# A change to a kernel

A Trainium2 kernel in Tile. Each change is traced through the code before it is run; then its result is given, and at the end why.

## The inputs

From the reference program:

~~~python
D_MODEL = 1024
BATCH = 1
SEQ = 512
DEPTH = 1
PLE_DIM = 256
ML_HEADS = 4
ML_DQK = 128
ML_DV = 256
ML_CONV = 4
ML_CHUNK = 64
SW_Q_HEADS = 16
SW_KV_HEADS = 4
SW_HEAD_DIM = 64
SW_WINDOW = 128
D_FF = 4 * D_MODEL
EPS = 1e-6
ML_QK_W = ML_HEADS * ML_DQK
ML_V_W = ML_HEADS * ML_DV
SW_Q_W = SW_Q_HEADS * SW_HEAD_DIM
SW_KV_W = SW_KV_HEADS * SW_HEAD_DIM
SPLIT_SIZES = (2 * ML_QK_W, ML_V_W, ML_V_W, 2 * ML_HEADS, SW_Q_W, SW_KV_W, SW_KV_W, D_MODEL, D_MODEL)
N_IN = sum(SPLIT_SIZES)
kernel_name = "hybrid_mlstm_swa_sink_parallel_block"
_drawn_inputs = setup_inputs
def setup_inputs(seed: int = 0) -> dict:
    key = jax.random.key(seed)
    ks = jax.random.split(key, 20)
    f32 = jnp.float32
    nrm = lambda k, shape, s: jax.random.normal(k, shape, f32) * s
    gain = lambda k, shape: 1.0 + 0.05 * jax.random.normal(k, shape, f32)
    b_if = jnp.concatenate([
        0.1 * jax.random.normal(ks[3], (DEPTH, ML_HEADS), f32),
        3.0 + 0.5 * jax.random.normal(ks[4], (DEPTH, ML_HEADS), f32),
    ], axis=-1)
    return {
        "x": jax.random.normal(ks[0], (BATCH, SEQ, D_MODEL), f32),
        "p": jax.random.normal(ks[1], (DEPTH, BATCH, SEQ, PLE_DIM), f32),
        "norm_mix_g": gain(ks[2], (DEPTH, D_MODEL)),
        "w_in": nrm(ks[5], (DEPTH, D_MODEL, N_IN), D_MODEL ** -0.5),
        "conv_qk": nrm(ks[6], (DEPTH, ML_CONV, 2 * ML_QK_W), ML_CONV ** -0.5),
        "b_if": b_if,
        "mlstm_norm_g": gain(ks[7], (DEPTH, ML_V_W)),
        "sinks": nrm(ks[8], (DEPTH, SW_Q_HEADS), 0.5),
        "w_branch_a": nrm(ks[9], (DEPTH, ML_V_W, D_MODEL), ML_V_W ** -0.5),
        "w_branch_b": nrm(ks[10], (DEPTH, SW_Q_W, D_MODEL), SW_Q_W ** -0.5),
        "w_out": nrm(ks[11], (DEPTH, D_MODEL, D_MODEL), D_MODEL ** -0.5),
        "norm_mlp_g": gain(ks[12], (DEPTH, D_MODEL)),
        "w_up": nrm(ks[13], (DEPTH, D_MODEL, D_FF), D_MODEL ** -0.5),
        "w_down": nrm(ks[14], (DEPTH, D_FF, D_MODEL), D_FF ** -0.5),
        "norm_ple_g": gain(ks[15], (DEPTH, D_MODEL)),
        "w_ple_gate": nrm(ks[16], (DEPTH, D_MODEL, D_MODEL), D_MODEL ** -0.5),
        "w_ple_proj": nrm(ks[17], (DEPTH, PLE_DIM, D_MODEL), PLE_DIM ** -0.5),
        "final_norm_g": gain(ks[18], (D_MODEL,)),
    }
def setup_inputs(seed=0):
    import zlib
    import numpy as np
    out = dict(_drawn_inputs(seed))
    spreads = {}
    factors = {'mlstm_norm_g': 3.946, 'sinks': 24.968, 'norm_ple_g': 26.211}
    for name, (base, spread) in spreads.items():
        noise = np.random.default_rng([zlib.crc32(name.encode()), seed]).standard_normal(out[name].shape)
        drawn = base * np.exp(spread * noise) if base else spread * noise
        out[name] = __import__('jax').numpy.asarray(drawn.astype(out[name].dtype))
    for name, factor in factors.items():
        out[name] = (out[name] * factor).astype(out[name].dtype)
    return out
~~~

## The kernel

This version passes the check below.

~~~python
from contextlib import ExitStack
import numpy as np
import concourse.bass as bass
import concourse.tile as tile
from concourse import mybir
from concourse._compat import with_exitstack
from concourse.masks import make_identity
F32 = mybir.dt.float32
F32R = mybir.dt.float32r
AF = mybir.ActivationFunctionType
ALU = mybir.AluOpType
AX = mybir.AxisListType
P = 128
S = 512
D = 1024
NT = S // P
KT = D // P
EPS = 1e-6
NEG = -1e30
NH = 4
DV = 256
DFF = 4096
PLE = 256
NACT = 36
WB = 4
WRB = 4
LOOK = 2
LMB = 4
LMW = 1088
@with_exitstack
def block_kernel(
    ctx: ExitStack,
    tc: tile.TileContext,
    x: bass.AP,
    p: bass.AP,
    w_qkml: bass.AP,
    w_vml: bass.AP,
    w_o: bass.AP,
    w_vsif: bass.AP,
    w_qsw: bass.AP,
    w_ksw: bass.AP,
    w_ga: bass.AP,
    w_gb: bass.AP,
    w_a: bass.AP,
    w_b: bass.AP,
    w_out: bass.AP,
    w_up: bass.AP,
    w_down: bass.AP,
    w_pg: bass.AP,
    w_pp: bass.AP,
    g_mix: bass.AP,
    g_ml: bass.AP,
    g_mlp: bass.AP,
    g_ple: bass.AP,
    g_fin: bass.AP,
    conv: bass.AP,
    b_if: bass.AP,
    sinks: bass.AP,
    out: bass.AP,
):
    nc = tc.nc
    V, A, G, T = nc.vector, nc.scalar, nc.gpsimd, nc.tensor
    def pool(stack, name, **kw):
        return stack.enter_context(tc.tile_pool(name=name, bufs=1, reuse_waits="tile", **kw))
    PSUM = bass.MemoryType.PSUM
    st_s, st_a, st_p = ctx.enter_context(ExitStack()), ctx.enter_context(ExitStack()), ctx.enter_context(ExitStack())
    cp = pool(ctx, "cp")
    wp = pool(ctx, "wp")
    bp = pool(ctx, "bp")
    ap = pool(st_a, "ap")
    c1 = pool(st_s, "c1", side="right")
    sp = pool(st_s, "sp", side="right")
    pp = pool(st_p, "pp", space=PSUM)
    n_names = [0]
    def nm(s):
        n_names[0] += 1
        return f"{s}_{n_names[0]}"
    def ps_g():
        return pp.tile([P, 512], F32, tag="g", bufs=2, name=nm("psg"))
    def ps_t():
        return pp.tile([P, 512], F32, tag="t", bufs=2, name=nm("pst"))
    def ps_a():
        return pp.tile([P, 1024], F32, tag="a", bufs=2, name=nm("psa"))
    def four_a():
        a0, a1 = ps_a(), ps_a()
        return [a0[:, :512], a0[:, 512:], a1[:, :512], a1[:, 512:]]
    def act_f(n="f"):
        return ap.tile([P, 512], F32, tag="act", bufs=NACT, name=nm(n))
    def act_r(n="r"):
        return ap.tile([P, 512], F32R, tag="act", bufs=NACT, name=nm(n))
    def act_hl(n="s"):
        return [act_r(n), act_r(n)]
    def big_hl(n):
        hl = [bp.tile([P, KT, 512], F32R, tag="big", bufs=2, name=nm(n)) for _ in range(2)]
        return hl, [[t[:, k, :] for t in hl] for k in range(KT)]
    def tk(n):
        return sp.tile([P, NH * (DV + 2)], F32, tag="tk", bufs=4, name=nm(n))
    def tok_scratch(n="lm"):
        return sp.tile([P, LMW], F32, tag="lm", bufs=LMB, name=nm(n))[:, :D]
    def head_values():
        t = sp.tile([P, LMW], F32R, tag="lm", bufs=LMB, name=nm("vh"))[:, : NT * (DV + 2)]
        return t.rearrange("p (s d) -> p s d", s=NT)
    def small(n, w, bufs=4):
        return cp.tile([P, w], F32, tag=f"{n}{w}", bufs=bufs, name=nm(n))
    def r32(t):
        return t.bitcast(F32)
    def split(dst, src, scale=None):
        if scale is None:
            done = A.copy(dst[0], src)
            V.tensor_sub(dst[1], src, r32(dst[0]))
            return done.ins
        else:
            A.activation(dst[0], src, AF.Copy, scale=scale)
            V.scalar_tensor_tensor(dst[1], src, scale, r32(dst[0]), ALU.mult, ALU.subtract)
    def load_raw(src, n):
        raw = wp.tile([P, 1024], F32, tag="wr", bufs=WRB, name=nm("wr"))
        nc.sync.dma_start(out=raw[:, :n], in_=src)
        return raw
    def load_w(src, n, dims, raw=None):
        if raw is None:
            raw = load_raw(src, n)
        parts = [wp.tile([P, 1024], F32R, tag=t, bufs=WB, name=nm(t))[:, :n] for t in ("wh", "wl")]
        split(parts, raw[:, :n])
        return [q.rearrange("p (k c) -> p k c", k=dims) for q in parts]
    def pairs(a, b):
        return [(a[0], b[0]), (a[0], b[1]), (a[1], b[0])]
    last_mm = [None]
    def chain(ps, ops, first, last, parts=False):
        for i, (l, r) in enumerate(ops):
            last_mm[0] = T.matmul(ps, l, r, start=first and i == 0, stop=last and i == len(ops) - 1, skip_group_check=parts)
    def quads(src, tags):
        t = []
        for i in range(len(tags)):
            if tags[i] == "wr":
                raw = wp.tile([P, 1024], F32, tag="wr", bufs=WRB, name=nm("wr"))[:, :1024]
            else:
                raw = tok_scratch("wq") if tags[i] == "lm" else sp.tile([P, 1024], F32, tag=tags[i], bufs=2, name=nm("wq"))
            nc.sync.dma_start(out=raw, in_=src[i])
            t.append(raw)
        return t
    def mm_T(ps, w, acts, first=True, last=True):
        ops = []
        for k in range(len(acts)):
            ops += pairs([q[:, k, :] for q in w], acts[k])
        chain(ps, ops, first, last)
    def mm_tok(ps, w, acts, m, first=True, last=True):
        ops = []
        for k in range(len(acts)):
            ops += pairs([q[:, m * P : (m + 1) * P] for q in acts[k]], [q[:, k, :] for q in w])
        chain(ps, ops, first, last)
    nc.scalar.preload_act_table_set("sqrt_and_others")
    ident = cp.tile([P, P], F32, name="ident")
    make_identity(nc, ident)
    ones = cp.tile([P, P], F32, name="ones")
    V.memset(ones, 1.0)
    eps_t = cp.tile([P, 1], F32, name="eps_t")
    V.memset(eps_t, EPS)
    zeros4 = c1.tile([4, P], F32, name="zeros4")
    V.memset(zeros4, 0.0)
    band = c1.tile([P, 2 * P], F32, name="band")
    G.memset(band, 0.0)
    G.affine_select(out=band, in_=band, pattern=[[1, 2 * P]], compare_op=ALU.is_gt, fill=NEG, base=0, channel_multiplier=-1)
    G.affine_select(out=band, in_=band, pattern=[[-1, 2 * P]], compare_op=ALU.is_ge, fill=NEG, base=P, channel_multiplier=1)
    tri = c1.tile([P, P], F32, name="tri")
    G.memset(tri, 0.0)
    G.affine_select(out=tri, in_=tri, pattern=[[1, P]], compare_op=ALU.is_ge, fill=NEG, base=0, channel_multiplier=-1)
    def cols(src, n, name, pool=cp):
        t = pool.tile([P, n], F32, name=name)
        nc.sync.dma_start(out=t, in_=src)
        return t
    xt = [tk("xt")[:, :D] for _ in range(NT)]
    def load_x(m, n=1):
        for c in range(n):
            o = slice(c * D // n, (c + 1) * D // n)
            nc.sync.dma_start(out=xt[m][:, o], in_=x[m * P : (m + 1) * P, o])
    grow = tok_scratch("grow")
    V.memset(grow, 0.0)
    nc.sync.dma_start(out=grow[:1, :], in_=g_mix)
    load_x(0, 2)
    vsif = [(0, 3), (3, 3), (6, 2)]
    wv = [load_raw(w_vsif[0, :, k0 * 264 : (k0 + n) * 264], n * 264) for k0, n in vsif]
    load_x(1)
    load_x(2)
    load_x(3)
    bif = c1.tile([P, 8], F32, name="bif")
    nc.sync.dma_start(out=bif, in_=b_if.broadcast_to([P, 8]))
    idle = ps_a()
    def stir(n):
        for i in range(n):
            tc.keep_in_program_order(T.matmul(idle[:, :P], ones, ones, start=True, stop=True))
    stir(9)
    gmix = ps_a()
    for c in range(2):
        T.matmul(gmix[:, c * 512 : (c + 1) * 512], ones, grow[:, c * 512 : (c + 1) * 512], start=True, stop=True)
    stir(4)
    def rstd_of(ss, n):
        w = ss.shape[1]
        sd = small("sd", w)
        A.activation(sd, ss, AF.Sqrt, bias=eps_t, scale=1.0 / n)
        rs = small("rs", w, 5)
        V.reciprocal(rs, sd)
        return rs
    xns = []
    def norm(m):
        xn = tok_scratch("xn")
        ss = small("ss", 1)
        A.activation(xn, xt[m], AF.Square, accum_out=ss)
        rs = rstd_of(ss, D)
        for c in range(2):
            o = slice(c * 512, (c + 1) * 512)
            V.scalar_tensor_tensor(xn[:, o], xt[m][:, o], rs, gmix[:, o], ALU.mult, ALU.mult)
        xns.append(xn)
    vs = []
    gt = c1.tile([P, NT, 8], F32, name="gt")
    h2, hT = big_hl("h")
    hf = []
    def turn(m):
        wide = ps_a() if m == NT - 1 else None
        for kq in range(2):
            ps = wide[:, kq * 512 : (kq + 1) * 512] if wide is not None else ps_t()
            for k in range(4):
                T.transpose(ps[:, k * P : (k + 1) * P], xns[m][:, kq * 512 + k * P : kq * 512 + (k + 1) * P], ident)
            done = split(
                [t[:, 4 * kq : 4 * kq + 4, m * P : (m + 1) * P] for t in h2],
                ps.rearrange("p (k c) -> p k c", k=4),
            )
        return done
    def values(m):
        ps = ps_g()
        for (k0, n), w in zip(vsif, wv):
            mm_tok(ps[:, :264], w, hT[k0 : k0 + n], m, first=k0 == 0, last=k0 == 6)
        t = sp.tile([P, 256], F32, tag="vs", bufs=4, name=nm("vs"))
        A.copy(t, ps[:, :256])
        vs.append(t)
        return V.tensor_add(gt[:, m, :], ps[:, 256:264], bif)
    norm(0)
    turn(0)
    wv = [load_w(None, n * 264, n, raw) for (_, n), raw in zip(vsif, wv)]
    norm(1)
    values(0)
    norm(2)
    turned = turn(1)
    with tc.issue_after(turned):
        norm(3)
    values(1)
    turn(2)
    turn(3)
    values(2)
    gate_in = values(3)
    def proj_T(wd, i, bank=ps_g):
        ps = bank()
        mm_T(ps, load_w(wd[i], KT * P, KT), hT)
        return ps
    HALF = [slice(0, 64), slice(64, 128)]
    keys = []
    for i in range(2):
        ps = proj_T(w_ksw, i, ps_t)
        keys.append(act_hl("kk"))
        split(keys[i], ps)
    gml = cols(g_ml, KT, "gml", c1)
    gmlp = cols(g_mlp, KT, "gmlp")
    gple = cols(g_ple, KT, "gple")
    cw = cols(conv, KT * 4, "cw", c1)
    sink = c1.tile([P, 16], F32, name="sink")
    nc.sync.dma_start(out=sink, in_=sinks.broadcast_to([P, 16]))
    dp = pool(ctx, "dp", space=bass.MemoryType.DRAM)
    god = [dp.tile([P, 2, 512], F32, name=nm("god")) for _ in range(4)]
    obanks = []
    def o_bank(i):
        if i in (0, 1, 6, 7):
            return ps_g()
        if i == 2:
            obanks.extend(four_a())
        return obanks[i - 2]
    def o_proj(i):
        ps = proj_T(w_o, i, lambda: o_bank(i))
        t = act_f("sgo")
        A.activation(t, ps, AF.Sigmoid)
        nc.gpsimd.dma_start(out=god[i // 2][:, i % 2, :], in_=t)
    pgi, pgf = ps_t(), ps_t()
    for m in range(NT):
        T.transpose(pgi[:4, m * P : (m + 1) * P], gt[:, m, :4], ident)
        T.transpose(pgf[:4, m * P : (m + 1) * P], gt[:, m, 4:], ident)
    ig = act_f("ig")[:4, :]
    fg = act_f("fg")[:4, :]
    V.tensor_copy(ig, pgi[:4, :])
    V.tensor_copy(fg, pgf[:4, :])
    lf = act_f("lf")[:4, :]
    V.scalar_tensor_tensor(lf, fg, -1.0, fg, ALU.mult, ALU.max)
    A.activation(lf, lf, AF.Exp, scale=-1.0)
    A.activation(lf, lf, AF.Ln, bias=1.0)
    V.scalar_tensor_tensor(lf, fg, 0.0, lf, ALU.min, ALU.subtract)
    mst = act_f("mst")[:4, :]
    V.tensor_tensor_scan(mst, lf, ig, 0.0, ALU.add, ALU.max)
    fl = act_f("fl")[:4, :]
    for c in range(NT):
        V.tensor_tensor_scan(fl[:, c * P : (c + 1) * P], lf[:, c * P : (c + 1) * P], zeros4, 0.0, ALU.add, ALU.add)
    rr = act_f("rr")[:4, :]
    V.tensor_sub(rr, fl, mst)
    rrd = dp.tile([4, 512], F32, name="rrd")
    nc.gpsimd.dma_start(out=rrd, in_=rr)
    gg = [act_f("gg")[:4, :] for _ in range(NT)]
    for t in range(NT):
        sl = slice(t * P, (t + 1) * P)
        V.tensor_sub(gg[t][:, sl], ig[:, sl], fl[:, sl])
        if t:
            V.tensor_scalar_add(gg[t][:, : t * P], gg[t - 1][:, : t * P], fl[:, t * P - 1 : t * P])
    em = act_f("em")[:4, :]
    A.activation(em, mst, AF.Exp, scale=-1.0)
    o_proj(0)
    o_proj(1)
    def h_part(tok, par):
        o = 0 if tok == 2 else 256
        return [[t[:, 2 * k + par - 1, o : o + 256] for t in h2] for k in range(4)]
    def hf_part(tok, par):
        return [hf[t + (2 if tok == 1 else 0)].rearrange("p (k two) c -> p k two c", two=2)[:, :, par - 1, :] for t in range(2)]
    with tc.issue_after(gate_in.ins):
        for m in range(NT):
            hf.append(tk("hf")[:, :D].rearrange("p (k c) -> p k c", k=KT))
            hi, lo = [r32(t[:, :, m * P : (m + 1) * P]) for t in h2]
            V.tensor_add(hf[m], hi, lo)
    A11, A12, A22 = h_part(1, 1), h_part(1, 2), h_part(2, 2)
    def h_sum(name, a, b, op):
        t = sp.tile([P, 4, 256], F32, tag="pT", bufs=2, name=nm(name))
        halves = [t[:, :, :P], t[:, :, P:]]
        for i in range(2):
            V.tensor_tensor(halves[i], a[i], b[i], op)
        return t, halves
    def h_split(t):
        f = []
        for kh in range(2):
            hl = [q.rearrange("p (k c) -> p k c", k=2) for q in act_hl("hS")]
            split(hl, t[:, 2 * kh : 2 * kh + 2, :])
            f += [[q[:, k, :] for q in hl] for k in range(2)]
        return f
    s1, s1h = h_sum("s1", hf_part(2, 1), hf_part(2, 2), ALU.add)
    s2, s2h = h_sum("s2", s1h, hf_part(1, 1), ALU.subtract)
    S2 = h_split(s2)
    S1 = h_split(s1)
    s4, _ = h_sum("s4", hf_part(1, 2), s2h, ALU.subtract)
    s3, _ = h_sum("s3", hf_part(1, 1), hf_part(2, 1), ALU.subtract)
    S3 = h_split(s3)
    S4 = h_split(s4)
    for i in range(2, 5):
        o_proj(i)
    pgc = ps_t()
    with tc.issue_after(last_mm[0].ins):
        for t in range(NT):
            for s in range(t + 1):
                c = (t * NT + s) * 4
                T.transpose(pgc[:, c : c + 4], gg[t][:, s * P : (s + 1) * P], ident[:4, :4])
            c = (NT * NT + t) * 4
            T.transpose(pgc[:, c : c + 4], em[:, t * P : (t + 1) * P], ident[:4, :4])
    gc = c1.tile([P, NT * NT + NT, 4], F32, name="gc")
    for t in range(NT):
        V.tensor_copy(gc[:, t * NT : t * NT + t + 1, :], pgc[:, t * NT * 4 : (t * NT + t + 1) * 4].rearrange("p (a b) -> p a b", b=4))
    V.tensor_copy(gc[:, NT * NT :, :], pgc[:, NT * NT * 4 : (NT * NT + NT) * 4].rearrange("p (a b) -> p a b", b=4))
    for i in range(5, 8):
        o_proj(i)
    vm = []
    for m in range(NT):
        t = tk("vm").rearrange("p (h d) -> p h d", h=NH)
        G.memset(t[:, :, DV:], 1.0)
        vm.append(t)
    def seven(form, prod, X, Y, Z, b, post):
        b11, b12, b21, b22 = b
        n = range(len(b11))
        for i in n:
            prod(X, A11, form(b11[i]), i, True)
        post("p1", X)
        for i in n:
            V.tensor_sub(b12[i], b22[i], b12[i])
            V.tensor_add(b11[i], b12[i], b11[i])
        for i in n:
            prod(X, A12, form(b21[i]), i, False, True)
        post("c11", X)
        for i in n:
            V.tensor_sub(b21[i], b21[i], b11[i])
            prod(Z, S2, form(b11[i]), i, True)
            V.tensor_sub(b11[i], b22[i], b11[i])
        post("t21", Z)
        for i in n:
            prod(Z, S1, form(b11[i]), i, False)
        post("t22", Z)
        for i in n:
            prod(Y, S3, form(b12[i]), i, True)
        post("c22", Y)
        for i in n:
            prod(Z, S4, form(b22[i]), i, False, True)
        post("c12", Z)
        for i in n:
            prod(Y, A22, form(b21[i]), i, False, True)
        post("c21", Y)
    def vml():
        raws = quads(w_vml, ["wr", "wr", "lm", "lm", "wr", "wr", "lm", "lm"])
        a, b = ps_a(), ps_a()
        X, Y, Z = [a[:, :512], a[:, 512:]], [b[:, :512], b[:, 512:]], [ps_g(), ps_g()]
        keep = {}
        def prod(ps, f, w, kh, first, last=False):
            for t in range(2):
                ops = []
                for k in range(2):
                    ops += pairs([h[:, t * P : (t + 1) * P] for h in f[2 * kh + k]], [h[:, k, :] for h in w])
                chain(ps[t], ops, first and kh == 0, last and kh == 1, True)
        def post(what, ps):
            for t in range(2):
                if what[0] == "c":
                    half, nh = int(what[1]), int(what[2]) - 1
                    o = vm[t + (2 if half == 1 else 0)][:, 2 * nh : 2 * nh + 2, :DV]
                    src = ps[t].rearrange("p (h d) -> p h d", h=2)
                if what == "p1":
                    keep["p1", t] = act_f("p1")
                    A.copy(keep["p1", t], ps[t])
                elif what == "c11":
                    A.copy(o, src)
                elif what[0] == "t":
                    keep[what, t] = act_f(what)
                    V.tensor_add(keep[what, t], ps[t], keep["p1", t])
                else:
                    k = keep["p1" if what == "c12" else "t" + what[1:], t]
                    V.tensor_add(o, src, k.rearrange("p (h d) -> p h d", h=2))
        seven(lambda r: load_w(None, 1024, 2, r), prod, X, Y, Z, [raws[2 * i : 2 * i + 2] for i in range(4)], post)
    vml()
    def gate_proj(wd):
        out_d = [None] * 4
        for j in range(2):
            raws = quads(wd[4 * j : 4 * j + 4], ["wr"] * 4 if j == 0 else ["pT"] * 2 + ["wr"] * 2)
            a, b = ps_a(), ps_a()
            two = lambda t: t.rearrange("p (n c) -> p n c", n=2)[:, :, :256]
            X, Y, Z = two(a), two(b), [ps_g()[:, :256], ps_g()[:, :256]]
            keep = {}
            res = [tok_scratch("gr").rearrange("p (n c) -> p n c", n=2) for _ in range(2)]
            def prod(ps, f, w, _, first, last=False):
                for t in range(2):
                    ops = []
                    for k in range(4):
                        ops += pairs([h[:, k, t * P : (t + 1) * P] for h in w], f[k])
                    chain(ps[:, t, :] if ps is not Z else ps[t], ops, first, last, True)
            def add(o, ps, k):
                if ps is Z:
                    for t in range(2):
                        V.tensor_add(o[:, t, :], ps[t], k[:, t, :])
                else:
                    V.tensor_add(o, ps, k)
            def post(what, ps):
                new = lambda: act_f(what).rearrange("p (n c) -> p n c", n=2)
                if what == "p1":
                    keep["p1"] = new()
                    A.copy(keep["p1"], ps)
                elif what[0] == "t":
                    keep[what] = new()
                    add(keep[what], ps, keep["p1"])
                else:
                    half, nh = int(what[1]), int(what[2]) - 1
                    o = res[nh][:, :, 256:] if half == 1 else res[nh][:, :, :256]
                    if what != "c11":
                        k = keep["p1" if what == "c12" else "t" + what[1:]]
                        add(k, ps, k)
                        ps = k
                    A.activation(o, ps, AF.Sigmoid)
            seven(lambda r: load_w(None, 1024, 4, r), prod, X, Y, Z, [raws[i : i + 1] for i in range(4)], post)
            for nh in range(2):
                d = dp.tile([P, 2, 512], F32, name=nm("gd"))
                nc.gpsimd.dma_start(out=d, in_=res[nh])
                out_d[2 * nh + j] = d
        return out_d
    loaded = {}
    def gate_of(put, i):
        if i % 2 == 0:
            loaded[0] = sp.tile([P, 2, 512], F32, tag="pT", bufs=2, name=nm("gl"))
            nc.sync.dma_start(out=loaded[0], in_=put[i // 2])
        return loaded[0][:, i % 2, :]
    gbd = gate_proj(w_gb)
    gad = gate_proj(w_ga)
    qs = {}
    def q_proj(i):
        ps = proj_T(w_qsw, i)
        qs[i] = act_hl("qs")
        split(qs[i], ps)
    for i in range(2):
        q_proj(i)
    qk = [None] * 8
    def qk_proj(i):
        ps = proj_T(w_qkml, i)
        acc = act_f("acc")
        A.activation(acc, ps, AF.Copy, scale=cw[:, i * 4 + 3 : i * 4 + 4])
        for s in range(1, 4):
            V.scalar_tensor_tensor(
                acc[:, s:], ps[:, : S - s], cw[:, i * 4 + 3 - s : i * 4 + 4 - s], acc[:, s:], ALU.mult, ALU.add
            )
        qk[i] = acc
    def silu(i):
        sg = act_f("sg")
        A.activation(sg, qk[i], AF.Sigmoid)
        V.scalar_tensor_tensor(qk[i], qk[i], P**-0.5 if i < 4 else 1.0, sg, ALU.mult, ALU.mult)
    yb = [None] * 8
    units = [(kp, gp, n) for kp in range(2) for gp in range(2) for n in range(NT)]
    probs = {}
    sinks_of = sink.rearrange("p (k a h g) -> p k a h g", k=2, a=2, h=2)
    def swa_probs(kp, gp, n):
        k0 = max(n - 1, 0) * P
        ls = ps_a()
        for g in range(2):
            q = qs[kp * 4 + 2 * gp + g]
            for i, (x, y) in enumerate(((0, 0), (0, 1), (1, 0))):
                for ab in range(2):
                    o = ls[:, ab * 512 + g * 256 : ab * 512 + (g + 1) * 256]
                    T.matmul(
                        o, q[x][HALF[ab], n * P : (n + 1) * P], keys[kp][y][HALF[ab], k0 : k0 + 256], start=i == 0, stop=i == 2
                    )
        W = P if n == 0 else 2 * P
        sk = sinks_of[:, kp, :, gp, :]
        lm3 = tok_scratch().rearrange("p (g k) -> p g k", g=4)[:, :, :W]
        mx = small("mx", 4)
        for g in range(4):
            V.tensor_tensor_reduce(
                lm3[:, g, :], ls[:, g * 256 : g * 256 + W], band[:, 256 - W :], 0.125, sk[:, g // 2, g % 2 : g % 2 + 1], ALU.add, ALU.max, mx[:, g : g + 1]
            )
        nmx = small("nmx", 4)
        V.tensor_scalar_mul(nmx, mx, -1.0)
        ds = small("ds", 4)
        V.tensor_sub(ds.rearrange("p (a g) -> p a g", a=2), sk, mx.rearrange("p (a g) -> p a g", a=2))
        es = small("es", 4)
        A.activation(es, ds, AF.Exp)
        sm = small("sm", 4)
        for g in range(4):
            A.activation(lm3[:, g, :], lm3[:, g, :], AF.Exp, bias=nmx[:, g : g + 1], accum_out=sm[:, g : g + 1])
        V.tensor_add(sm, sm, es)
        rc = small("rc", 4)
        V.reciprocal(rc, sm)
        V.tensor_tensor(lm3, lm3, rc.unsqueeze(2).broadcast_to([P, 4, W]), ALU.mult)
        probs[kp, gp, n] = lm3
    def swa_out(kp, gp, n):
        nk = 1 if n == 0 else 2
        lm3 = probs.pop((kp, gp, n))
        pt = ps_a()
        for j in range(nk):
            for g in range(4):
                c = j * 512 + g * P
                T.transpose(pt[:, c : c + P], lm3[:, g, j * P : (j + 1) * P], ident)
        pT = sp.tile([P, 1024], F32, tag="pT", bufs=2, name=nm("pT"))
        A.copy(pT[:, : nk * 512], pt[:, : nk * 512])
        o = ps_t()[:, :256]
        for j in range(nk):
            for ab in range(2):
                c = (2 * kp + ab) * 64
                T.matmul(
                    o[HALF[ab], :],
                    vs[n + 1 - nk + j][:, c : c + 64],
                    pT[:, j * 512 + ab * 256 : j * 512 + (ab + 1) * 256],
                    start=j == 0,
                    stop=j == nk - 1,
                )
        for g in range(2):
            i = kp * 4 + 2 * gp + g
            if n == 0:
                yb[i] = act_hl("yb")
            split([t[:, n * P : (n + 1) * P] for t in yb[i]], o[:, g * P : (g + 1) * P])
    fill = [("q", 2), ("q", 3), ("k", 0), ("k", 4), ("q", 4), ("q", 5), ("k", 1), ("q", 6), ("q", 7), ("k", 5), ("k", 2), ("k", 6), ("k", 3)]
    for u in range(LOOK):
        swa_probs(*units[u])
    for u in range(16):
        if u not in (5, 9, 13):
            kind, i = fill.pop(0)
            (q_proj if kind == "q" else qk_proj)(i)
        if u + LOOK < 16:
            swa_probs(*units[u + LOOK])
        swa_out(*units[u])
    qk_proj(7)
    for h in range(NH):
        silu(h)
        silu(4 + h)
    hs = [[act_f("hs") for _ in range(2)] for _ in range(NH)]
    hd = c1.tile([P, NH, NT], F32, name="hd")
    hss = c1.tile([P, NH, NT], F32, name="hss")
    wts = {}
    def h_of(h, t):
        return hs[h][t // 2][:, (t % 2) * DV : (t % 2 + 1) * DV]
    def ml_weights(h):
        pr = sp.tile([P, 512], F32, tag="pr", bufs=2, name=nm("pr"))
        nc.sync.dma_start(out=pr, in_=rrd[h : h + 1, :].broadcast_to([P, 512]))
        dg = act_f("dg")
        V.tensor_tensor(
            dg.rearrange("p (t j) -> p t j", t=NT),
            pr.rearrange("p (t j) -> p t j", t=NT),
            tri.unsqueeze(1).broadcast_to([P, NT, P]),
            ALU.add,
        )
        if h < 2:
            room = bp.tile([P, KT, 512], F32R, tag="big", bufs=2, name=nm("wT"))
            w0, w1, l0, l1 = [room[:, k, :] for k in range(4)]
            w2 = [room[:, 4, : 2 * P], room[:, 4, 2 * P :]]
        else:
            w0, w1, l0, l1 = [act_r("wT") for _ in range(4)]
            w2 = [sp.tile([P, 2 * P], F32R, tag="vs", bufs=4, name=nm("wT")) for _ in range(2)]
        wT = [(w0, l0), (w1[:, : 3 * P], l1[:, : 3 * P]), w2, (w1[:, 3 * P :], l1[:, 3 * P :])]
        vhl = [head_values() for _ in range(2)]
        for s in range(NT):
            split([v[:, s, :] for v in vhl], vm[s][:, h, :])
            dm = act_f("dm")
            n0 = s * P
            for t in range(s, NT):
                src = dg if t == s else pr
                A.activation(
                    dm[:, t * P : (t + 1) * P],
                    src[:, t * P : (t + 1) * P],
                    AF.Exp,
                    bias=gc[:, t * NT + s, h : h + 1],
                )
            psc = ps_t()
            T.matmul(psc[:, n0:], qk[4 + h][:, n0 : n0 + P], qk[h][:, n0:], start=True, stop=True)
            V.tensor_mul(dm[:, n0:], psc[:, n0:], dm[:, n0:])
            split(wT[s], dm[:, n0:])
        wts[h] = wT, vhl
    def ml_out(h):
        wT, vhl = wts.pop(h)
        for t in range(NT):
            pn = ps_t()
            ops = []
            for s in range(t + 1):
                ops += pairs([w[:, (t - s) * P : (t - s + 1) * P] for w in wT[s]], [v[:, s, :] for v in vhl])
            chain(pn[:, : DV + 2], ops, True, True)
            A.copy(h_of(h, t), pn[:, :DV])
            V.tensor_copy(hd[:, h, t : t + 1], pn[:, DV : DV + 1])
        den = small("den", NT, 2)
        V.scalar_tensor_tensor(den, hd[:, h, :], -1.0, hd[:, h, :], ALU.mult, ALU.max)
        V.tensor_max(den, den, gc[:, NT * NT :, h])
        rd = small("rd", NT, 3)
        V.reciprocal(rd, den)
        jk = act_f("jk")
        for t in range(NT):
            A.activation(jk[:, :DV], h_of(h, t), AF.Square, scale=rd[:, t : t + 1], accum_out=hss[:, h, t : t + 1])
        return rd
    def ml_norm(heads, rds):
        n = len(heads) * NT
        rs = rstd_of(hss[:, heads[0] : heads[-1] + 1, :].rearrange("p h t -> p (h t)"), DV)
        for j, h in enumerate(heads):
            V.tensor_mul(rs[:, j * NT : (j + 1) * NT], rs[:, j * NT : (j + 1) * NT], rds[j])
            for t in range(NT):
                V.tensor_scalar_mul(h_of(h, t), h_of(h, t), rs[:, j * NT + t : j * NT + t + 1])
    t2 = [None] * 8
    def branch_b(i):
        ps = ps_g()
        mm_T(ps, load_w(w_b[i], KT * P, KT), yb)
        t2[i] = act_f("gb")
        V.tensor_mul(t2[i], ps, gate_of(gbd, i))
    ya = []
    def ya_of(h):
        if not ya:
            ya.extend(big_hl("ya")[1])
        for i in (2 * h, 2 * h + 1):
            sg = act_f("sy")
            pt = ps_t()
            for t in range(NT):
                T.transpose(pt[:, t * P : (t + 1) * P], h_of(h, t)[:, (i % 2) * P : (i % 2 + 1) * P], ident)
            V.scalar_tensor_tensor(sg, pt, gml[:, i : i + 1], gate_of(god, i), ALU.mult, ALU.mult)
            split(ya[i], sg)
    ml_weights(0)
    rds = []
    for h in range(NH):
        branch_b(2 * h)
        if h + 1 < NH:
            ml_weights(h + 1)
        rds.append(ml_out(h))
        branch_b(2 * h + 1)
        if h == 1:
            ml_norm([0, 1], rds)
        elif h > 1:
            ml_norm([h], rds[h:])
            ya_of(h - 2)
    ya_of(2)
    ya_of(3)
    mg = []
    for i in range(8):
        ps = ps_g()
        mm_T(ps, load_w(w_a[i], KT * P, KT), ya)
        sg = act_f("sga")
        V.tensor_mul(sg, ps, gate_of(gad, i))
        G.tensor_tensor(sg, sg, t2[i], ALU.add)
        m_ = act_hl("mg")
        split(m_, sg)
        mg.append(m_)
    st_s.close()
    st_p.close()
    xp = pool(ctx, "xp", side="right")
    pp = pool(ctx, "pq", space=PSUM)
    XK = xp.tile([P, NT, D], F32, name="xk")
    xk = [XK[:, m, :] for m in range(NT)]
    for m in range(NT):
        nc.sync.dma_start(out=xk[m], in_=x[m * P : (m + 1) * P, :])
    def pair():
        return pp.tile([P, 2, 512], F32, tag="pair", bufs=3, name=nm("psp"))
    def ps_g():
        return pp.tile([P, 512], F32, tag="g", bufs=2, name=nm("psg"))
    def columns_of(dst, k, g):
        ps = pair()[:, 0, :]
        for m in range(NT):
            T.transpose(ps[:, m * P : (m + 1) * P], xk[m][:, k * P : (k + 1) * P], ident)
        split(dst[k], ps, g[:, k : k + 1])
    x1b, x1 = big_hl("x1")
    for nh in range(2):
        if nh == 0:
            a, b = pair(), pair()
            pv = [a[:, 0, :], a[:, 1, :], b[:, 0, :], b[:, 1, :]]
        else:
            a = pair()
            pv = [a[:, 0, :], a[:, 1, :], ps_g(), ps_g()]
        for c in range(4):
            w = load_w(w_out[nh * 4 + c], 2 * 512, 2)
            for m in range(NT):
                mm_tok(pv[m], w, mg[2 * c : 2 * c + 2], m, first=c == 0, last=c == 3)
        for m in range(NT):
            o = xk[m][:, nh * 512 : (nh + 1) * 512]
            V.tensor_add(o, pv[m], o)
        for k in range(4):
            columns_of(x1, 4 * nh + k, gmlp)
    st_a.close()
    st_m, st_n = ExitStack(), ExitStack()
    np_ = pool(st_n, "np")
    mp = pool(st_m, "mp")
    F = lambda: mp.tile([P, 8, 256], F32, tag="F", bufs=1, name=nm("F"))
    A21, A11, A22, A12, S1, S2, S3, S4 = range(8)
    rB = mp.tile([P, 512], F32, name="rB")
    p1 = np_.tile([P, 2, 512], F32, name="p1")
    psr = pair()[:, 0, :]
    for m in range(NT):
        junk = np_.tile([P, 7 * 256], F32, tag="uf", bufs=8, name=nm("junk"))[:, :D]
        ss = small("ss", 1)
        A.activation(junk, xk[m], AF.Square, accum_out=ss)
        dg = mp.tile([P, 512], F32, tag="rt", bufs=3, name=nm("dg"))[:, :P]
        V.tensor_scalar_mul(dg, ident, rstd_of(ss, D))
        T.matmul(psr[:, m * P : (m + 1) * P], ones, dg, start=True, stop=True)
    A.copy(rB, psr)
    def load_down(q):
        raws = []
        for c in range(8):
            if c < 6:
                t = np_.tile([P, 1024], F32, tag="wd", bufs=6, name=nm("wd"))
            else:
                t = wp.tile([P, 1024], F32, tag="wr", bufs=WRB, name=nm("wr"))[:, :1024]
            nc.sync.dma_start(out=t, in_=w_down[q * 8 + c])
            raws.append(t)
        return raws
    def up(q, uf):
        fs = None
        for f in range(8):
            ps = ps_g()
            mm_T(ps, load_w(w_up[q * 8 + f], KT * P, KT), x1)
            a = mp.tile([P, 512], F32, tag="rt", bufs=3, name=nm("rt"))
            V.scalar_tensor_tensor(a, ps, 0.0, rB, ALU.max, ALU.mult)
            if f % 2 == 0:
                fs = F()
            o = 2 * (f % 2)
            A.activation(fs[:, o : o + 2, :].rearrange("p a b -> p (a b)"), a, AF.Square)
            if f % 2:
                hl = [np_.tile([P, 7 * 256], F32R, tag="uf", bufs=8, name=nm("uf")) for _ in range(2)]
                cut = 3 * 256 if f == 7 else 0
                if cut:
                    split([t[:, :cut] for t in hl], fs[:, 1:4, :].rearrange("p a b -> p (a b)"))
                V.tensor_add(fs[:, S1, :], fs[:, A21, :], fs[:, A22, :])
                V.tensor_sub(fs[:, S3, :], fs[:, A11, :], fs[:, A21, :])
                V.tensor_sub(fs[:, S2, :], fs[:, S1, :], fs[:, A11, :])
                V.tensor_sub(fs[:, S4, :], fs[:, A12, :], fs[:, S2, :])
                split([t[:, cut:] for t in hl], fs[:, 1 + cut // 256 :, :].rearrange("p a b -> p (a b)"))
                uf.append(hl)
    def down(q, uf):
        raws = load_down(q)
        b11, b12, b21, b22 = [[raws[4 * kh + i] for kh in range(2)] for i in range(4)]
        X, Y, Z = pair(), pair(), pair()
        def form(raw):
            return load_w(None, 1024, 2, raw)
        def prod(ps, a, w, kh, first, last):
            for t in range(2):
                o = (a - 1) * 256 + t * P
                ops = []
                for k in range(2):
                    ops += pairs([h[:, o : o + P] for h in uf[2 * kh + k]], [h[:, k, :] for h in w])
                chain(ps[:, t, :], ops, first and kh == 0, last and kh == 1, True)
        def acc(ps, toks, n):
            o = XK[:, 2 * toks : 2 * toks + 2, n * 512 : (n + 1) * 512]
            return V.tensor_add(o, ps, o)
        def acc_p1(toks, n):
            if q == 3:
                tc.keep_in_program_order(acc(p1, toks, n))
        for kh in range(2):
            V.tensor_sub(b12[kh], b22[kh], b12[kh])
        for kh in range(2):
            w = form(b11[kh])
            prod(X, A11, w, kh, True, False)
            V.tensor_add(b11[kh], b12[kh], b11[kh])
            w = form(b11[kh])
            prod(Y, S2, w, kh, True, False)
        if q == 0:
            A.copy(p1, X)
        else:
            V.tensor_add(p1, X, p1)
        acc(Y, 1, 1)
        for kh in range(2):
            w = form(b21[kh])
            prod(X, A12, w, kh, False, True)
            V.tensor_sub(b21[kh], b21[kh], b11[kh])
        acc(X, 1, 0)
        for kh in range(2):
            prod(Y, S3, form(b12[kh]), kh, False, False)
        acc(Y, 0, 1)
        acc_p1(0, 1)
        for kh in range(2):
            V.tensor_sub(b11[kh], b22[kh], b11[kh])
            prod(Z, S1, form(b11[kh]), kh, True, False)
        acc(Z, 0, 1)
        acc_p1(1, 1)
        acc_p1(0, 0)
        for kh in range(2):
            prod(Y, A22, form(b21[kh]), kh, False, True)
        acc(Y, 0, 0)
        for kh in range(2):
            prod(Z, S4, form(b22[kh]), kh, False, True)
        acc(Z, 1, 1)
    def ple_rows():
        ep = pool(st_n, "ep")
        pT = [[ep.tile([P, 512], F32R, name=nm("pT")) for _ in range(2)] for _ in range(2)]
        for m in range(NT):
            t = ep.tile([P, PLE], F32, tag="ptok", bufs=4, name=nm("ptok"))
            nc.sync.dma_start(out=t, in_=p[m * P : (m + 1) * P, :])
            ps = ps_g()
            for k in range(2):
                T.transpose(ps[:, k * P : (k + 1) * P], t[:, k * P : (k + 1) * P], ident)
            for k in range(2):
                split([q[:, m * P : (m + 1) * P] for q in pT[k]], ps[:, k * P : (k + 1) * P])
        return pT
    for q in range(4):
        uf = []
        up(q, uf)
        if q == 3:
            st_m.close()
            pT = ple_rows()
        down(q, uf)
    wp0 = load_w(w_pp[0], 2 * 512, 2)
    st_n.close()
    tp = pool(ctx, "tp")
    pe = [tp.tile([P, D], F32, name=nm("pe")) for _ in range(NT)]
    gfin = tp.tile([P, D], F32, name="gfin")
    nc.sync.dma_start(out=gfin, in_=g_fin.broadcast_to([P, D]))
    V.tensor_scalar_mul(gfin, gfin, -(D**0.5) / 8192)
    def ple(nh, w):
        for m in range(NT):
            ps = ps_g()
            mm_tok(ps, w, pT, m)
            evicted = A.copy(pe[m][:, nh * 512 : (nh + 1) * 512], ps)
        return evicted.ins
    x2b, x2 = big_hl("x2")
    for k in range(4):
        columns_of(x2, k, gple)
    ple(0, wp0)
    for k in range(4, 8):
        columns_of(x2, k, gple)
    evicted = ple(1, load_w(w_pp[1], 2 * 512, 2))
    rk = []
    fs = cp.tile([P, NT, 4], F32, name="fs")
    with tc.issue_after(evicted):
        for m in range(NT):
            junk = tp.tile([P, D], F32, tag="junk", bufs=1, name=nm("junk"))
            ss = small("ss", 1)
            A.activation(junk, xk[m], AF.Square, accum_out=ss)
            rk.append(rstd_of(ss, D))
    def tmp(n):
        return tp.tile([P, 512], F32, tag="tmp", bufs=8, name=nm(n))
    def gate(m, c, n, ps):
        sg = tmp("sgp")
        A.activation(sg[:, :n], ps, AF.Sigmoid, scale=rk[m])
        if (m, c) == (NT - 1, D - 256):
            nc.scalar.preload_act_table_set("sqrt_and_others")
        pr = tmp("prod")[:, :n]
        V.tensor_mul(pr, sg[:, :n], pe[m][:, c : c + n])
        part = xk[m][:, c : c + n]
        if m < NT - 1:
            V.tensor_add(part, part, pr)
        else:
            V.scalar_tensor_tensor(part, part, -1.0, pr, ALU.mult, ALU.subtract)
        if c < D - 256:
            A.activation(sg[:, :n], part, AF.Square, accum_out=fs[:, m, c // 256 : c // 256 + 1])
        return part
    def one(n):
        return tp.tile([P, 1], F32, tag=n, bufs=4, name=nm(n))
    def inv_sqrt(ss):
        bits, y, t = one("bits"), one("iy"), one("it")
        I = mybir.dt.int32
        V.tensor_scalar(bits.bitcast(I), ss.bitcast(I), 1, None, ALU.logical_shift_right)
        V.tensor_scalar(y.bitcast(I), bits.bitcast(I), -1.0, float(0x5F3759DF), ALU.mult, ALU.add)
        for three in (3.0, 12.0, 768.0):
            V.tensor_scalar(t, y, y, ss, ALU.mult, ALU.mult)
            V.tensor_scalar(y, t, three, y, ALU.subtract, ALU.mult)
        return y
    def final(m, s, part):
        ss = one("fss")
        V.tensor_tensor_reduce(tmp("sq")[:, :256], part, part, 1.0, s, ALU.mult, ALU.add, ss)
        if m < NT - 1:
            rs = inv_sqrt(ss)
        else:
            sd, rs = one("fsd"), one("frs")
            A.activation(sd, ss, AF.Sqrt, scale=2.0**-26)
            V.reciprocal(rs, sd)
        o = xk[m][:, 512:]
        if m < NT - 1:
            A.activation(zs[m], zs[m], AF.Copy, scale=rs)
            nc.sync.dma_start(out=out[m * P : (m + 1) * P, :512], in_=zs[m])
            V.scalar_tensor_tensor(o, o, rs, gfin[:, 512:], ALU.mult, ALU.mult)
            nc.sync.dma_start(out=out[m * P : (m + 1) * P, 512:], in_=o)
        else:
            V.scalar_tensor_tensor(o, o, rs, gfin[:, 512:], ALU.mult, ALU.mult)
            nc.sync.dma_start(out=out[m * P : (m + 1) * P, 512:], in_=o)
            A.activation(zs[m], zs[m], AF.Copy, scale=rs)
            nc.scalar.dma_start(out=out[m * P : (m + 1) * P, :512], in_=zs[m])
    a, b = pair(), pair()
    pv = [a[:, 0, :], a[:, 1, :], b[:, 0, :], b[:, 1, :]]
    for c in range(4):
        w = load_w(w_pg[c], 2 * 512, 2)
        for m in range(NT):
            mm_tok(pv[m], w, x2[2 * c : 2 * c + 2], m, first=c == 0, last=c == 3)
    zs = []
    for m in range(NT):
        gate(m, 0, 512, pv[m])
        zs.append(tp.tile([P, 512], F32, name=nm("z")))
        V.tensor_mul(zs[m], xk[m][:, :512], gfin[:, :512])
    wg = [load_w(w_pg[4 + c], 2 * 512, 2) for c in range(4)]
    for m in range(NT):
        for o in (0, 256):
            ps = ps_g()[:, :256]
            for c in range(4):
                mm_tok(ps, [q[:, :, o : o + 256] for q in wg[c]], x2[2 * c : 2 * c + 2], m, first=c == 0, last=c == 3)
            part = gate(m, 512 + o, 256, ps)
            if o == 0:
                s = one("fse")
                V.tensor_scalar(s, fs[:, m, :1], fs[:, m, 2:3], D * EPS, ALU.add, ALU.add)
        final(m, s, part)
_ORDER = [
    "x", "p", "w_qkml", "w_vml", "w_o", "w_vsif", "w_qsw", "w_ksw", "w_ga", "w_gb", "w_a", "w_b", "w_out",
    "w_up", "w_down", "w_pg", "w_pp", "g_mix", "g_ml", "g_mlp", "g_ple", "g_fin", "conv", "b_if", "sinks",
]
def _t_form(w, kt=KT):
    k, n = w.shape
    c = k // (kt * P)
    return w.reshape(c, kt, P, n // P, P).transpose(3, 0, 2, 1, 4).reshape(n // P * c, P, kt * P)
def _tok_form(w, kt, width):
    k, n = w.shape
    c = k // (kt * P)
    return w.reshape(c, kt, P, n // width, width).transpose(3, 0, 2, 1, 4).reshape(n // width * c, P, kt * width)
def _halves(w):
    return w.reshape(4, 2, P, 2, 2, 256).transpose(4, 1, 3, 2, 0, 5).reshape(8, P, 1024)
def _quarters(w):
    return w.reshape(2, 2, 2, P, 2, 512).transpose(0, 2, 4, 3, 1, 5).reshape(8, P, 1024)
def _heads(w):
    k = w.shape[0]
    return w.reshape(k, 2, 2, 4, 64).transpose(0, 1, 3, 2, 4).reshape(k, 1024)
def _columns(g):
    return g.reshape(-1, P).T
def _layout(i):
    w = i["w_in"][0]
    down = i["w_down"][0]
    return {
        "x": i["x"][0],
        "p": i["p"][0, 0],
        "w_qkml": _t_form(w[:, 0:1024]),
        "w_vml": _quarters(w[:, 1024:2048]).reshape(2, 4, P, 1024).transpose(1, 0, 2, 3).reshape(8, P, 1024),
        "w_o": _t_form(w[:, 2048:3072]),
        "w_vsif": _tok_form(np.concatenate([w[:, 4360:4616], w[:, 3072:3080]], axis=1), 8, 264),
        "w_qsw": _t_form(_heads(w[:, 3080:4104])),
        "w_ksw": _t_form(w[:, 4104:4360]),
        "w_ga": _halves(w[:, 4616:5640]),
        "w_gb": _halves(w[:, 5640:6664]),
        "w_a": _t_form(i["w_branch_a"][0]),
        "w_b": _t_form(_heads(i["w_branch_b"][0].T).T),
        "w_out": _tok_form(i["w_out"][0], 2, 512),
        "w_up": _t_form(i["w_up"][0]),
        "w_down": np.concatenate([_quarters(down[q * 1024 : (q + 1) * 1024]) for q in range(4)], axis=0),
        "w_pg": _tok_form(i["w_ple_gate"][0], 2, 512),
        "w_pp": _tok_form(i["w_ple_proj"][0], 2, 512),
        "g_mix": i["norm_mix_g"],
        "g_ml": _columns(i["mlstm_norm_g"][0]),
        "g_mlp": _columns(i["norm_mlp_g"][0]),
        "g_ple": _columns(i["norm_ple_g"][0]),
        "g_fin": i["final_norm_g"][None, :],
        "conv": i["conv_qk"][0].reshape(4, KT, P).transpose(2, 1, 0).reshape(P, KT * 4),
        "b_if": i["b_if"],
        "sinks": i["sinks"],
    }
def kernel(**inputs):
    import concourse.bacc as _bacc
    from concourse.bass_utils import run_bass_kernel_spmd as _run
    given = {k: np.asarray(v) for k, v in inputs.items()}
    nc = _bacc.Bacc("TRN2", target_bir_lowering=False, num_devices=1)
    laid = _layout(given)
    arrays, args = {}, []
    for name in _ORDER:
        a = np.ascontiguousarray(laid[name])
        arrays[f"in_{name}"] = a
        args.append(nc.dram_tensor(f"in_{name}", a.shape, mybir.dt.from_np(a.dtype), kind="ExternalInput").ap())
    args.append(nc.dram_tensor("out_0", (S, D), F32, kind="ExternalOutput").ap())
    with tile.TileContext(nc) as tc:
        block_kernel(tc, *args)
    r = _run(nc, [arrays], core_ids=[0])
    return r.results[0]["out_0"].reshape(1, S, D)
~~~

## The check

Each version is built for the chip and then run in the instruction-level simulator with its race detector on. The run must end, and the outputs must be finite and agree with the reference within bounds. A version can fail by a data race, a semaphore race, a deadlock, NaN or inf, wrong values, a read of memory that it has not written, or a refusal by the build. The simulator fills memory that was never written with NaN and refuses most reads of bytes that still belong to an earlier tile. Tile gives a tile its slot at its first write; tiles of one tag take their slots in the order in which the code first writes them, while other ready work may be reordered; a deadlock over slots is found when the kernel is built.

## Change 1, to the kernel above

~~~diff
--- before.py
+++ after.py
@@ -21,7 +21,7 @@
 DV = 256
 DFF = 4096
 PLE = 256
-NACT = 36
+NACT = 30
 WB = 4
 WRB = 4
 LOOK = 2
@@ -229,9 +229,8 @@
         ps = ps_g()
         for (k0, n), w in zip(vsif, wv):
             mm_tok(ps[:, :264], w, hT[k0 : k0 + n], m, first=k0 == 0, last=k0 == 6)
-        t = sp.tile([P, 256], F32, tag="vs", bufs=4, name=nm("vs"))
-        A.copy(t, ps[:, :256])
-        vs.append(t)
+        vs.append([sp.tile([P, 256], F32R, tag=t, bufs=4, name=nm(t)) for t in ("vs", "vl")])
+        split(vs[m], ps[:, :256])
         return V.tensor_add(gt[:, m, :], ps[:, 256:264], bif)
     norm(0)
     turn(0)
@@ -528,7 +527,9 @@
         V.tensor_add(sm, sm, es)
         rc = small("rc", 4)
         V.reciprocal(rc, sm)
-        V.tensor_tensor(lm3, lm3, rc.unsqueeze(2).broadcast_to([P, 4, W]), ALU.mult)
+        V.tensor_tensor(lm3[:, :2, :], lm3[:, :2, :], rc[:, :2].unsqueeze(2).broadcast_to([P, 2, W]), ALU.mult)
+        for g in range(2, 4):
+            A.activation(lm3[:, g, :], lm3[:, g, :], AF.Copy, scale=rc[:, g : g + 1])
         probs[kp, gp, n] = lm3
     def swa_out(kp, gp, n):
         nk = 1 if n == 0 else 2
@@ -538,19 +539,21 @@
             for g in range(4):
                 c = j * 512 + g * P
                 T.transpose(pt[:, c : c + P], lm3[:, g, j * P : (j + 1) * P], ident)
-        pT = sp.tile([P, 1024], F32, tag="pT", bufs=2, name=nm("pT"))
-        A.copy(pT[:, : nk * 512], pt[:, : nk * 512])
+        pT = [sp.tile([P, 1024], F32R, tag=t, bufs=2, name=nm(t)) for t in ("pT", "pL")]
+        split([t[:, : nk * 512] for t in pT], pt[:, : nk * 512])
         o = ps_t()[:, :256]
         for j in range(nk):
-            for ab in range(2):
-                c = (2 * kp + ab) * 64
-                T.matmul(
-                    o[HALF[ab], :],
-                    vs[n + 1 - nk + j][:, c : c + 64],
-                    pT[:, j * 512 + ab * 256 : j * 512 + (ab + 1) * 256],
-                    start=j == 0,
-                    stop=j == nk - 1,
-                )
+            v = [t[:, :] for t in vs[n + 1 - nk + j]]
+            for i, (x, y) in enumerate(((0, 0), (0, 1), (1, 0))):
+                for ab in range(2):
+                    c = (2 * kp + ab) * 64
+                    T.matmul(
+                        o[HALF[ab], :],
+                        v[x][:, c : c + 64],
+                        pT[y][:, j * 512 + ab * 256 : j * 512 + (ab + 1) * 256],
+                        start=j == 0 and i == 0,
+                        stop=j == nk - 1 and i == 2,
+                    )
         for g in range(2):
             i = kp * 4 + 2 * gp + g
             if n == 0:
@@ -591,8 +594,10 @@
             w0, w1, l0, l1 = [room[:, k, :] for k in range(4)]
             w2 = [room[:, 4, : 2 * P], room[:, 4, 2 * P :]]
         else:
-            w0, w1, l0, l1 = [act_r("wT") for _ in range(4)]
-            w2 = [sp.tile([P, 2 * P], F32R, tag="vs", bufs=4, name=nm("wT")) for _ in range(2)]
+            room = sp.tile([P, 2, 512], F32R, tag="pL", bufs=2, name=nm("wT"))
+            w0, w1 = [room[:, k, :] for k in range(2)]
+            l0, l1 = [act_r("wT") for _ in range(2)]
+            w2 = [sp.tile([P, 2 * P], F32R, tag=t, bufs=4, name=nm("wT")) for t in ("vs", "vl")]
         wT = [(w0, l0), (w1[:, : 3 * P], l1[:, : 3 * P]), w2, (w1[:, 3 * P :], l1[:, 3 * P :])]
         vhl = [head_values() for _ in range(2)]
         for s in range(NT):
~~~

### Trace

1. Hunks in order.
 - `NACT` 36 to 30: the slot count of tag "act" (2048 B per slot), pool `ap`.
 - `values`: `vs[m]` becomes a hi/lo pair in tags "vs" and a new "vl" (F32R, 4 × 1024 B), filled by `split`.
 - `swa_probs`: normalisation of g 0,1 stays on Vector, and g 2,3 become Scalar copies scaled by `rc[:, g]`.
 - `swa_out`: `pT` becomes a pair in tags "pT" and new "pL" (2 × 4096 B), with three products instead of one into `o`.
 - `ml_weights`, h ≥ 2: w0,w1 come from a "pL" tile, only l0,l1 from "act", and w2 from "vs"/"vl".

2. Space. Added: 4·1024 + 2·4096 = 12288 B. Removed: 6·2048 = 12288 B. The total is unchanged, and the later pools on the right open after `st_s` closes, so the space sum closes.

3. `values`. The calls run m = 0,1,2,3 and append once each, so `vs[m]` exists when `split(vs[m], ps[:, :256])` runs. `A.copy` writes hi, then `V.tensor_sub` writes lo from PSUM and hi. A Vector instruction has one PSUM input here, which is legal. `gt` still reads columns 256:264. Closed.

4. Scaled copies in `swa_probs`. `lm3[:, g, :]` is [P, W] and `rc[:, g:g+1]` is [P, 1]; g = 0,1 are covered by the broadcast and g = 2,3 by the loop. Every g is scaled once, after `V.reciprocal(rc, sm)`. Correct.

5. `swa_out`. At n=0, nk=1: columns 0:512 of both tiles are written, and only j=0 is read (0:512). At n=3, nk=2: 0:1024 is written and read. Products are (0,0),(0,1),(1,0): hi·hi, hi·lo, lo·hi. Start is at j=0,i=0 for each `ab`, and the halves occupy partitions 0:64 and 64:128. Could the second start clear the first half's bits? The Trainium skill's PSUM page limits the clear to the bank × the 32-partition quadrants written, so quadrants 0,1 and 2,3 stay apart. Stop comes at the last j with i=2. Numerics close.

6. `ml_weights` for h = 2,3. `room[:, 0]` and `room[:, 1]` are w0 and w1 of 512 columns; w1 is cut at 3P for s=1 and s=3; w2 is 256 wide in each tag. The two "pL" slots serve h=2 and h=3 after the attention tiles are finished. Two slots suffice.

7. Does the "act" tag with 30 slots carry the early phase? Keys take 4, S1..S4 16, `gg` 4, `em` 1: 25, plus an `sgo` makes 26. In `vml`: 4 + 16 + p1 2 + t21 2 + t22 2 = 26. `gate_proj` needs 4 + 16 + 3 = 23. These fit.

8. The attention loop. Before it: keys 4 + qs0,1 4 = 8.
 - u=0: q2 makes 10, yb0,1 makes 14.
 - u=1: q3 makes 16; probs of unit 3 are the last reader of qs0,1, leaving 12.
 - u=2,3: k0,k4 make 14. u=4: q4 16, yb2,3 20. u=5: qs2,3 and keys[0] go, leaving 14.
 - u=6,7: 17. u=8: q6 19, yb 23. u=9: 19. u=10,11,12: q7,k5,k2 make 23, yb 27. u=13: qs6,7 and keys[1] go, leaving 21.
 - u=14,15 and `qk_proj(7)`: 24 = 16 yb + 8 qk.
 The peak is 27, so this phase fits.

9. The mLSTM loop, from 24.
 - `ml_weights(0)`: dg and one dm give 26, then qk0,qk4 go: 22.
 - h=0: `branch_b(0)` 23; `ml_weights(1)` peaks at 25 and leaves 21; `ml_out(0)` writes two hs tiles: 23; `branch_b(1)` 24.
 - h=1: `branch_b(2)` 25; `ml_weights(2)` adds dg, dm, l0, l1, at most 29, then frees dg, dm, qk2, qk6: 25 with l0,l1 alive; `ml_out(1)` 27 (jk briefly 28); `branch_b(3)` 28.
 - h=2: `branch_b(4)` 29.

10. The 29 by owner: yb 16, qk3 and qk7 2, t2[0..4] 5, hs of heads 0,1 4, l0/l1 of head 2 2. Next in order is `ml_weights(3)`: `dg = act_f("dg")` takes slot 30. Then `dm = act_f("dm")` for s=0 needs a 31st.

11. Can any owner let go before dm is written?
 - yb: the last reader is `branch_b(7)`. Its PSUM tile in tag "g" (2 slots) needs `branch_b(5)` evacuated into t2[5], an "act" tile first written after this dm. No.
 - qk3/qk7: read by four psc matmuls in tag "t" (2 slots). psc for s=0,1 can run, but s=2 needs psc 0 released by `V.tensor_mul(dm[:, n0:], psc[:, n0:], dm[:, n0:])`, which needs dm. No.
 - l0,l1 of head 2: read by `ml_out(2)`, whose pn tiles follow all four psc in tag "t", and whose hs writes follow dm in "act". No.
 - hs of heads 0,1: read by `ya_of`, whose tiles come still later in both tags. No.
 - t2: held until the final merge. No.
 - dg: its diagonal blocks feed the very dm writes that wait. No.

12. Check of this count against 36. There the base is 16+2+5+4+4 = 31; dg, dm0, w0, l0 give 35; dm0 goes, dm1 brings 35 again; its multiplication releases psc 1, psc 2 and 3 run, and qk3/qk7 are freed (33), so w1,l1 make 35. It fits 36, so the count agrees with the passing constant. The new version by the same walk needs 29 + dg + dm0 + l0 = 32. Two slots were given back by moving w0,w1 for each of heads 2 and 3, but six were removed.

13. Weighing. Numerics, shapes, space and PSUM flags close. The slot shortage in step 11 follows from order within tags, so no other ready work breaks it, and it is met while the kernel is built. The forecast is a deadlock over "act" slots at the first dm of `ml_weights(3)`.

Verdict before the run: it deadlocks (chance of passing: 4 in 100).

### Result

The version deadlocked.

~~~text
DeadlockException: Deadlock detected!
Tile pst_725_4165 (needed by I-4166, InstMatmult from kernel.py::616) is waiting for a slot of tag 't' of pool 'pp' (bufs=2); all of that tag's slots are held by pst_721_4144, pst_723_4155.
Tile gl_754_4327 (needed by I-4328, InstDMACopy from kernel.py::470) is waiting for a slot of tag 'pT' of pool 'sp' (bufs=2); all of that tag's slots are held by gl_710_4123, gl_746_4281.
Tile dm_720_4139 (needed by I-4140, InstActivation from kernel.py::609) is waiting for a slot of tag 'act' of pool 'ap' (bufs=30); all of that tag's slots are held by acc_598_3581, acc_607_3647, dg_712_4128, gb_641_3766, gb_667_3902, gb_672_3935, gb_702_4075, gb_709_4122, hs_616_3676, hs_617_3677, hs_618_3678, hs_619_3679, wT_677_3944, wT_678_3945, yb_358_2281, yb_359_2282, yb_360_2285, yb_361_2286, yb_432_2681, yb_433_2682, yb_434_2685, yb_435_2686, yb_501_3045, yb_502_3046, yb_503_3049, yb_504_3050, yb_569_3410, yb_570_3411, yb_571_3414, yb_572_3415.
Tile psg_762_4382 (needed by I-4389, InstMatmult from kernel.py::130) is waiting for a slot of tag 'g' of pool 'pp' (bufs=2); all of that tag's slots are held by psg_735_4231, psg_749_4295.
Tile wh_809_4605 (needed by I-4607, InstTensorCopy from kernel.py::109) is waiting for a slot of tag 'wh' of pool 'wp' (bufs=4); all of that tag's slots are held by wh_764_4385, wh_786_4487, wh_794_4527, wh_801_4565.
Tile wr_838_4759 (needed by I-4760, InstDMACopy from kernel.py::117) is waiting for a slot of tag 'wr' of pool 'wp' (bufs=4); all of that tag's slots are held by wr_808_4603, wr_815_4641, wr_823_4681, wr_830_4719.
If the tiles on a line above must be live at the same time, raise bufs= for their tag or give some of them another tag.
  line 1004, in kernel: with tile.TileContext(nc) as tc:
~~~

## Trying a fix

Steps 10 and 11 found this fault: dm_720_4139 is the 31st "act" tile of bufs=30. Its holders include dg_712_4128 and head 2's wT_677_3944 and wT_678_3945. The repair moves those two out; head 0's `room` leaves rows 5 to 7 unused.

~~~diff
--- before.py
+++ after.py
@@ -578,4 +578,5 @@
     hss = c1.tile([P, NH, NT], F32, name="hss")
     wts = {}
+    rooms = []
     def h_of(h, t):
         return hs[h][t // 2][:, (t % 2) * DV : (t % 2 + 1) * DV]
@@ -592,4 +593,5 @@
         if h < 2:
             room = bp.tile([P, KT, 512], F32R, tag="big", bufs=2, name=nm("wT"))
+            rooms.append(room)
             w0, w1, l0, l1 = [room[:, k, :] for k in range(4)]
             w2 = [room[:, 4, : 2 * P], room[:, 4, 2 * P :]]
@@ -597,5 +599,5 @@
             room = sp.tile([P, 2, 512], F32R, tag="pL", bufs=2, name=nm("wT"))
             w0, w1 = [room[:, k, :] for k in range(2)]
-            l0, l1 = [act_r("wT") for _ in range(2)]
+            l0, l1 = [rooms[0][:, k, :] for k in (5, 6)] if h == 2 else [act_r("wT") for _ in range(2)]
             w2 = [sp.tile([P, 2 * P], F32R, tag=t, bufs=4, name=nm("wT")) for t in ("vs", "vl")]
         wT = [(w0, l0), (w1[:, : 3 * P], l1[:, : 3 * P]), w2, (w1[:, 3 * P :], l1[:, 3 * P :])]
~~~

`ml_weights(3)` starts from 27: dg, dm0 and l0 make 30, dm1 replaces dm0, and psc 2 and 3 free qk3 and qk7 before l1. Later, `ya_of(0)` frees head 0's hs through its two transposed banks, and head 3's pn chains free l0 and l1 before its second hs tile. Each peak is exactly 30. Space is unchanged, and `ya` takes the big slots only after `ml_out(2)`. No margin remains, so a miscount or an unmet numeric fault is the risk. Chance of passing: 84 in 100.

The patched version was refused by the build.

~~~text
DOES NOT COMPILE: (Matmult: I-2276)Source Kernel "kernel:"File "kernel.py",line 550 [INTERNAL_ERROR] [NCC_IXCG864] ISA check failed
 6# 0x00005556BFB8259B in bin/walrus_driver
[cut]
~~~

### A second try, on top of the first

The first try's fault is gone: the slot deadlock no longer shows, and the build now refuses a fault it hid. Line 550 is cut after NCC_IXCG864, with no reason given. I-2276 is likely the second of six matmuls before yb_358_2281, so `ab` = 1, i = 0. It writes `o[HALF[ab], :]`, partitions 64:128, with 64 stationary columns. The change made `v` and `pT` F32R. The Trainium skill's PSUM page says float32r matmuls force col_grp=0xf, which the column tile at 64 does not suit. Other F32R outputs start at partition 0 and span 128. A repair can do that here: one matmul takes both heads' 128 value columns against 512 probability columns, and `split` reads rows 0:64 from columns 0:256 and rows 64:128 from 256:512.

~~~diff
--- before.py
+++ after.py
@@ -542,22 +542,22 @@
         pT = [sp.tile([P, 1024], F32R, tag=t, bufs=2, name=nm(t)) for t in ("pT", "pL")]
         split([t[:, : nk * 512] for t in pT], pt[:, : nk * 512])
-        o = ps_t()[:, :256]
+        o = ps_t()
         for j in range(nk):
-            v = [t[:, :] for t in vs[n + 1 - nk + j]]
+            v = [t[:, kp * P : (kp + 1) * P] for t in vs[n + 1 - nk + j]]
             for i, (x, y) in enumerate(((0, 0), (0, 1), (1, 0))):
-                for ab in range(2):
-                    c = (2 * kp + ab) * 64
-                    T.matmul(
-                        o[HALF[ab], :],
-                        v[x][:, c : c + 64],
-                        pT[y][:, j * 512 + ab * 256 : j * 512 + (ab + 1) * 256],
-                        start=j == 0 and i == 0,
-                        stop=j == nk - 1 and i == 2,
-                    )
+                T.matmul(
+                    o,
+                    v[x],
+                    pT[y][:, j * 512 : (j + 1) * 512],
+                    start=j == 0 and i == 0,
+                    stop=j == nk - 1 and i == 2,
+                )
         for g in range(2):
             i = kp * 4 + 2 * gp + g
             if n == 0:
                 yb[i] = act_hl("yb")
-            split([t[:, n * P : (n + 1) * P] for t in yb[i]], o[:, g * P : (g + 1) * P])
+            for ab in range(2):
+                c = ab * 256 + g * P
+                split([t[HALF[ab], n * P : (n + 1) * P] for t in yb[i]], o[HALF[ab], c : c + P])
     fill = [("q", 2), ("q", 3), ("k", 0), ("k", 4), ("q", 4), ("q", 5), ("k", 1), ("q", 6), ("q", 7), ("k", 5), ("k", 2), ("k", 6), ("k", 3)]
     for u in range(LOOK):
~~~

The output now starts at partition 0, spans 128 partitions and fills exactly one 512-column bank, as other F32R matmuls do. The off-diagonal blocks are finite and never read. Each `split` keeps its source and destinations on the same partitions, with one PSUM input. No tile is added, so slots and space stand, and the earlier slot deadlock is already past. The cut message leaves the cause inferred, and the numerics have still not run. Chance of passing: 88 in 100.

The patched version passed the check.

The run confirms both repairs together: the slots suffice, the build accepts the full-width F32R product, and the values agree; the patched version was not run on a chip. The first patch was run alone and met the build's refusal; the second was not run without the first. The patch cures both faults and keeps the hi/lo split and `NACT = 30`. Head 0's `room` now stays held until `ml_out(2)`. Half of each product in `o` goes unread.

## Why change 1 failed

The deciding rule for the deadlock is the stated one: tiles of one tag get their slots in the order of first write, so a holder whose last reader sits behind the waiting tile cannot leave. The kernel before the change had 36 slots against a need of 35; moving w0 and w1 to "pL" saved three at the peak while six were removed, which left 32 against 30.

The second fault is in the build's instruction check. The Trainium skill's PSUM page says that float32r matmuls force col_grp=0xf, so an output on the 64-column tile that starts at partition 64 likely does not suit them. The earlier F32 `vs` and `pT` were not under that rule, so `o[HALF[ab], :]` was accepted. The passing run agrees with this reading: the matmul kept its F32R operands and changed the output to all 128 partitions, with wider operands to match. It changed the start partition and the width at once, so it does not tell which of the two was refused. The cause of the refusal is still inferred, as the message gives no reason.

On a chip. The build stops while the instructions are being ordered, so no program exists and nothing reaches a chip.

The trace in hindsight. Steps 9 to 11 decided the forecast and hold: the walk from 24 to 29, the owner list, and dm as the missing 31st tile. Step 12's 35 and 32 and step 2's 12288 against 12288 recount to the same values. Step 5 asked whether the second start could clear the first half's bits, but not whether an F32R matmul may write only 64 partitions, in particular 64:128. Step 13's "Numerics, shapes, space and PSUM flags close" was therefore too strong: the build refused that output form. The patched version ran with steps 3, 4 and the hi/lo products of step 5 in place, and its values agreed. Step 6's two "pL" slots sufficed there too, with l0 and l1 of head 2 moved elsewhere.

To carry over. When a change lowers the slot count of a tag to pay for new tiles, recount the live tiles of that tag at its tightest point, here the first `dm` of `ml_weights(3)`. Check too whether each holder's last reader sits behind the very tile that waits. When operands become F32R, check also the partitions that each matmul writes, because a form legal for F32 can be refused.
